# A change to a kernel

A Trainium2 kernel in raw Bass. Each change is traced through the code before it is run; then its result is given, and at the end why.

## The inputs

From the reference program:

~~~python
D_MODEL = 1024
BATCH = 1
SEQ = 256
DEPTH = 1
ATTN_HEADS = 6
ATTN_HEAD_DIM = 64
ATTN_WIDTH = ATTN_HEADS * ATTN_HEAD_DIM
MOBA_BLOCK = 256
MOBA_TOPK = 3
MOBA_QUERY_CHUNK = 64
SSD_HEADS = 6
SSD_HEAD_DIM = 64
SSD_WIDTH = SSD_HEADS * SSD_HEAD_DIM
SSD_GROUPS = 2
SSD_STATE = 128
SSD_CONV = 4
SSD_CHUNK = 128
XBC_WIDTH = SSD_WIDTH + 2 * SSD_GROUPS * SSD_STATE
POOL_WINDOWS = (2, 4, 8, 16)
POOL_GROUPS = len(POOL_WINDOWS)
POOL_GROUP_DIM = 64
POOL_WIDTH = POOL_GROUPS * POOL_GROUP_DIM
MIX_WIDTH = ATTN_WIDTH + SSD_WIDTH + POOL_WIDTH
IN_PROJ_WIDTH = 3 * ATTN_WIDTH + SSD_WIDTH + XBC_WIDTH + SSD_HEADS + POOL_WIDTH
FFN_HIDDEN = ((8 * D_MODEL // 3 + 255) // 256) * 256
NORM_EPS = 1e-6
NEG_INF = -1e30
CTX_LEN = 256
GRID_W = 64
N_HEADS = 8
HEAD_DIM = 64
D_ATTN = N_HEADS * 2 * HEAD_DIM
D_HYENA = D_MODEL
SHORT_CONV = 3
FILTER_EMB = 33
FILTER_ORDER = 64
DECAY_TARGET = 1e-2
FAST_DECAY_PCT = 0.3
SLOW_DECAY_PCT = 1.5
D_FF = 2816
ROPE_THETA = 10000.0
def setup_inputs(seed=0):
    out = dict(first_inputs(seed))
    for name, value in second_inputs(seed + 1).items():
        if name != "x":
            out[name + "_2"] = value
    return out
def setup_inputs(seed=0):
    import zlib
    import numpy as np
    out = dict(_drawn_inputs(seed))
    spreads = {}
    factors = {'conv_b': 3.688,
     'b_ada_2': 3.528,
     'norm_g_2': 4.758,
     'hy_conv_b_2': 8.0,
     'filt_b1_2': 6.502,
     'filt_b2_2': 5.885,
     'filt_b3_2': 4.794,
     'filt_freq_2': 8.0,
     'lambda_k1_2': 8.0,
     'subln_g_2': 8.0}
    for name, (base, spread) in spreads.items():
        noise = np.random.default_rng([zlib.crc32(name.encode()), seed]).standard_normal(out[name].shape)
        drawn = base * np.exp(spread * noise) if base else spread * noise
        out[name] = jnp.asarray(drawn.astype(out[name].dtype))
    for name, factor in factors.items():
        out[name] = (out[name] * factor).astype(out[name].dtype)
    return out
~~~

## The kernel

This version passes the check below. Parts that the changes do not touch are left out, as marked.

~~~python
from contextlib import ExitStack
import numpy as np
import concourse.bass as bass
from concourse import mybir
F32 = mybir.dt.float32
F32R = mybir.dt.float32r
ALU = mybir.AluOpType
ACT = mybir.ActivationFunctionType
AX = mybir.AxisListType
P = 128
D = 1024
KD = D // P
T = 256
FH = 2816
KH = FH // P
RAW = 5
HL = 3
# ... lines 18 to 97 left out
TURNS = {
# ... lines 99 to 120 left out
SHIFT3 = 126
NORMED3 = 14
OUT_PARTS = ((0, 0, 512), (0, 512, 512), (1, 0, 512), (1, 512, 256), (1, 768, 256))
PIECES = ((4, 0, 4, 0), (6, 0, 2, 1), (7, 2, 2, 1), (5, 4, 4, 0), (3, 4, 2, 1), (2, 6, 2, 1))
PIECES_OF_PAIR = (2, 3, 5, 6)
# ... lines 126 to 131 left out
def since(kind, m):
    turns = list(TURNS[kind])
    return sum(TURNS[kind][t] for t in turns[:turns.index(m)])
# ... lines 135 to 137 left out
        self.k0, self.first, self.last, self.bank, self.oc = k0, first, last, bank, oc
# ... lines 139 to 155 left out
def plan():
    st = {"in1": stage_slabs("in1", N_IN1 - 1, banks=(0, 1))}
    for x in st["in1"]:
        x.j += 1
        x.bank = IN_BANKS[x.j]
# ... lines 161 to 172 left out
        st[name] = stage_slabs(name, banks=(0, 1))
    for name in ("hy_out", "da_out"):
        st[name] = stage_slabs(name)
    st["o2"] = row_slabs_of("o2", KD)
    st["up3"] = stage_slabs("up3", 2 * KH, cols=T + 2)
    for x in st["up3"][NORMED3:]:
        x.cols = 2 * T
    st["down3"] = row_slabs_of("down3", KH)
    work = []
    for name in ("in1", "out1", "up1", "down1", "up2", "down2"):
# ... lines 183 to 185 left out
    for name in ("k2", "v2") + WOVEN + ("da_out", "o2", "up3", "down3"):
        work += st[name]
    rides = {}
    for n in range(12):
        rides["up1", 3 * n + 5] = [n]
# ... lines 191 to 193 left out
    for j in range(3, 43):
        more = 1 if n < N_BOTH else 2
        rides["up2", j] = list(range(n, n + more))
        n += more
    uses, ring, w = [0] * 8, [], 0
    for s, x in enumerate(work):
# ... lines 200 to 208 left out
        else:
            x.use = uses[x.bank]
# ... lines 211 to 216 left out
def build(nc, d, out):
    st, work, ring = plan()
    with ExitStack() as ctx:
        def keep(name, shape, dt=F32):
            return ctx.enter_context(nc.sbuf_tensor(name, shape, dt))
        def place(at, name, shape, dt=F32):
            with ExitStack() as held:
                if at:
                    held.enter_context(nc.sbuf_tensor(f"below_{name}", [P, at // 4], F32))
                return held.enter_context(nc.sbuf_tensor(name, shape, dt))
        names = {}
        def sem(name):
            if name not in names:
                names[name] = ctx.enter_context(nc.semaphore(name))
            return names[name]
        KB = 1024
        xin = place(0, "xin", [P, KD, T])
        xr = keep("xr", [P, 2, D])
        ctxT = place(0, "ctxT", [P, KD, T])
        ut = place(0, "ut", [P, KD, T])
        xc = keep("xc", [P, 2, D])
        con = keep("con", [P, NCON])
        par = keep("par", [P, NPAR - FIRST])
        mod = keep("mod", [P, 9 * KD, 2])
        gmod = keep("gmod", [P, 9, KD])
        small = keep("small", [P, 256])
        cols8 = keep("cols8", [P, 4, KD])
        idle = keep("idle", [P, 16])
        gain_mem = nc.dram_tensor("gain_mem", (6 * KD, P), F32).ap()
        ygc1 = place(0, "ygc1", [P, 512])
        rinv = keep("rinv", [P, T])
        rtmp = keep("rtmp", [P, T])
        raw = keep("raw", [P, RAW, D])
        hi = keep("hi", [P, HL, D], F32R)
# ... lines 251 to 260 stand in the diff
        vtok = place(29 * KB, "vtok", [P, 2, 384])
        prob = place(32 * KB, "prob", [P, 2, 2, 384])
        pT = place(38 * KB, "pT", [P, 2, 2, 384])
        rcount = place(44 * KB, "rcount_s", [P, 2, T])
        poolw = place(46 * KB, "poolw", [P, 2, P])
        seg = place(47 * KB, "seg", [P, 12, P])
# ... lines 267 to 277 left out
        sq = place(84 * KB, "sq", [P, KD, T])
# ... lines 279 to 282 left out
        H = place(0, "H", [P, 2, KH, 2, T], F32R)
        sg = place(88 * KB, "sg", [P, 2, 2 * T])
        cvec = place(92 * KB, "cvec", [P, KD, T])
        sqc = place(44 * KB, "sqc", [P, KD, T])
# ... lines 287 to 290 left out
        ric = place(66 * KB, "ric", [P, T])
# ... lines 292 to 324 left out
        parts3 = place(52 * KB, "parts3", [P, 2, KD, T], F32R)
# ... lines 326 to 339 left out
        def yg_piece(tt, half):
            if tt < 2:
                return ygx[:, tt, 512 * half:512 * half + 512]
# ... lines 343 to 345 left out
        ps = ctx.enter_context(nc.psum_tensor("ps", [P, 8, 512], F32))
# ... lines 347 to 356 left out
        bank_free = [sem(f"bank_free{b}") for b in range(BANKS)]
        block = ctx.enter_context(nc.Block())
        PAIRS = {"up1": 0, "up2": KH, "up3": 2 * KH}
        STREAMS = ("x", "c")
        def hidden(x, q, half):
            return H[:, :, q, half, :] if x.name == "up2" else H[:, 0, q, half, :]
        def streams(ap):
            return ap.rearrange("p (s n) -> p s n", s=2)
        def gate_tile(x, q):
# ... lines 366 to 371 stand in the diff
            q = {"pre2": 0, "mod2": 3, "pre3": 6}[m[:4]]
            s = 1 if m[-1] == "c" else 0
            return mod[:, 8 * q + k, s:s + 1]
        def gain_of(m, k):
            row = ["pre2x", "pre2c", "post2x", "post2c", "mod2x", "mod2c", "post_mix2", "pre3",
                   "post3"].index(m)
# ... lines 378 to 405 left out
        def _(pool):
            pool.memset(wdt[:, :, :], 0.0).then_inc(sem("zeroed"), 1)
            pool.memset(ysq[:, 1:3, :], 0.0).then_inc(sem("zeroed"), 1)
            n = 0
            def step(ins):
                nonlocal n
# ... lines 412 to 424 stand in the diff
            pool.wait_ge(sem("nl"), since("nl", "mix1") + KD)
            pool.wait_ge(sem("sq"), since("sq", "mix1") + KD)
            pool.wait_ge(slab_used, 4)
            pool.dma_start(xr[:, :, :], d["x_rows"]).then_inc(sem("rows_landed"), 16)
            pool.wait_ge(slab_used, 6)
            pool.dma_start(row_ffn[:, :], d["norm_rows"][0:1, :].broadcast_to([P, D])).then_inc(sem("rows_landed"), 16)
# ... lines 431 to 436 left out
            for lvl in range(4):
                w, a, to = 1 << lvl, sums[lvl], sums[lvl + 1]
                if lvl == 2:
                    a = a[:, 1:2, :]
                step(pool.tensor_tensor(to[:, :, w:T], a[:, :, w:T], a[:, :, 0:T - w], ALU.add))
                step(pool.tensor_copy(to[:, :, 0:w], a[:, :, 0:w]))
            for g, s in enumerate((pools[0:64, 0, :], pools[64:128, 2, :], pools[0:64, 4, :],
# ... lines 444 to 446 left out
                pool.tensor_tensor(pools[h0:h0 + 64, tl, :], s, u1[h0:h0 + 64, POOL1 + tl, :],
                                   ALU.subtract).then_inc(sem("pool_in_ready"), 1)
            pool.dma_start(ctxT[:, :, :], d["ctx"]).then_inc(sem("ctx_landed"), 16)
            def times_row(x, b, to, row, m):
                w = slice(b % 2 * 512, b % 2 * 512 + 512)
                pool.wait_ge(bank_free[b], x.uses[b] + 1)
                pool.tensor_tensor(to[:, b // 2, w], xr[:, b // 2, w], row[:, w], ALU.mult)\
                    .then_inc(sem("xg_pool"), 1)
            pool.wait_ge(sem("rows_landed"), 32)
            for b in range(2):
                times_row(st["out1"][-1], b, xgr, row_ffn, "ffn1")
            pool.wait_ge(sem("nl"), since("nl", "ffn1") + TURNS["nl"]["ffn1"])
# ... lines 459 to 465 stand in the diff
                pool.dma_start(gain_mem[rows, :], gain_cols[0:rows.stop - rows.start, :])\
                    .then_inc(sem("gain_rows_landed"), 16)
                pool.wait_ge(sem("gain_rows_landed"), landed)
            gain_out(1, slice(0, KD), 16)
            pool.dma_start(row_pre2[:, :], gain_flat[0:D].unsqueeze(0).broadcast_to([P, D]))\
                .then_inc(sem("gain_rows_landed"), 16)
            pool.wait_ge(sem("xg"), since("xg", "pre2c") + KD)
# ... lines 473 to 494 left out
            pool.wait_ge(slab_used, st["up2"][-1].s + 1)
            pool.wait_ge(sem("hl_done"), 2 * KH)
# ... lines 497 to 514 left out
            for m, k in enumerate((kre, kim)):
                for half in range(2):
# ... lines 517 to 519 left out
                    step(pool.tensor_tensor(odd, even, odd, ALU.subtract))
                    pool.tensor_copy(even, spare).then_inc(sem("kernel_folded"), 1)
                    pool.wait_ge(sem("kernel_folded"), 2 * m + half + 1)
            for x in st["hy_v"]:
                pool.wait_ge(bank_free[x.bank], x.use + 1)
                pool.tensor_tensor(u[:, x.j, :], u[:, x.j, :], cvt[:, x.j % 4, :], ALU.mult)\
                    .then_inc(sem("u_ready"), 1)
            for g in range(4):
# ... lines 528 to 531 left out
                pool.tensor_tensor(halves(proj, ft, half), yt[:, 0:2, :], yt[:, 2:4, :], ALU.subtract)\
# ... lines 533 to 535 left out
                if ft:
                    pool.wait_ge(sem("re_summed"), g + 1)
                    pool.wait_ge(sem("yf_ready"), g + 1)
                    for m, y in enumerate((proj, spec_im)):
# ... lines 540 to 542 left out
                        pool.tensor_tensor(high, low, high, ALU.subtract).then_inc(sem("folded"), 1)
# ... lines 544 to 553 left out
            pool.wait_ge(sem("nl"), since("nl", "pre3") + TURNS["nl"]["pre3"])
            pool.wait_ge(sem("rinv"), since("rinv", "rows2") + TURNS["rinv"]["rows2"])
            for pair in range(4):
                w = slice(2 * pair, 2 * pair + 2)
                step(pool.tensor_tensor(xn3[:, w, :], nh[:, w, x_].bitcast(F32), nl[:, w, x_].bitcast(F32), ALU.add))
                pool.tensor_tensor(xn3[:, w, :], xn3[:, w, :], rinv[:, :].unsqueeze(1).broadcast_to([P, 2, T]),
                                   ALU.mult).then_inc(sem("xg_pool"), 1)
        @block.scalar
        def _(act):
            act.dma_start(first[:, :], d["params"][:, 0:FIRST]).then_inc(sem("par_landed"), 16)
            def split(s):
                if s >= len(work):
                    return
                x = work[s]
                r, h, n = x.g % RAW, s % HL, x.kt * P
                act.wait_ge(raw_landed[r], 16 * (x.g // RAW) + 16)
                if s >= HL:
                    act.wait_ge(slab_used, s - HL + 1)
                act.activation(hi[:, h, 0:n], raw[:, r, 0:n], ACT.Copy).then_inc(hi_done, 1)
            def prime(n, func):
                act.activation(idle[:, n:n + 1], cc("one"), func)
            def got(x):
# ... lines 576 to 597 stand in the diff
                        split(x.s + HL)
                    act.wait_ge(slab_used, x.s + 1)
                    if q >= 2:
                        act.wait_ge(sem("hl_done"), base + q - 1)
                    act.activation(sg[:, q % 2, 0:x.cols], got(x), ACT.Silu)\
                       .then_inc(bank_free[x.bank], 1)
                    if q:
                        split(x.s + HL)
                else:
                    split(x.s + HL)
                    act.wait_ge(bank_free[x.bank], x.use + 1)
                    act.activation(hidden(x, q, 0), gate_tile(x, q), ACT.Copy).then_inc(sem("hh_done"), 1)
            def feed(name):
                prime(1, ACT.Silu)
                for x in st[name]:
                    up(x)
                    if name == "up3" and 4 <= x.j < 4 + KD:
                        k = x.j - 4
                        act.wait_ge(sem("xg_pool"), 6 + k // 2 + 1)
                        act.activation(parts3[:, 0, k, :], xn3[:, k, :], ACT.Identity, bias=shift_of("pre3", k))\
                           .then_inc(sem("nh"), 1)
            def rounded(m, src, k, cols):
                act.wait_ge(sem("xg"), since("xg", m) + k + 1)
                act.activation(nh[:, k, cols], src[:, k, :], ACT.Identity, bias=shift_of(m, k)).then_inc(sem("nh"), 1)
            def row_square(m, n, col, src, to=None):
                if n >= (2 if to is None else 1):
                    act.wait_ge(sem("sq"), since("sq", m) + n - (1 if to is None else 0))
                act.activation(squares[:, n % 2, :] if to is None else to, src, ACT.Square,
                               accum_out=small[:, col:col + 1]).then_inc(sem("sq"), 1)
            def row_root(m, n, parts, squared, col, part, to):
                act.wait_ge(sem("acc"), since("acc", m) + parts)
                act.wait_ge(sem("sq"), since("sq", m) + squared)
                act.activation(small[:, to:to + 1], small[:, col:col + 1], ACT.Sqrt,
                               scale=1.0 / D, bias=small[:, part:part + 1]).then_inc(sem("root"), 1)
# ... lines 632 to 636 left out
            def pieces_rounded(m, between):
                if m == "pre3":
                    act.wait_ge(slab_used, st["o2"][-1].s + 1)
                    act.activation(nh[:, :, T:T + 2], mod[:, 6 * KD:7 * KD, 0:1].broadcast_to([P, KD, 2]), ACT.Copy)\
                       .then_inc(sem("nh"), 1)
# ... lines 642 to 645 left out
                       .then_inc(sem("nh"), 1)
                    if between and n == 1:
                        between()
            def square(m, k, src, scale=1.0):
                act.activation(sq[:, k, :], src, ACT.Square, scale=scale).then_inc(sem("sq"), 1)
            def root(m, to=None, src=None, bias="eps"):
                act.wait_ge(sem("stat"), since("stat", m) + TURNS["stat"][m])
                act.activation(rtmp[:, :] if to is None else to, ps[:, STAT, 0:T] if src is None else src,
                               ACT.Sqrt, scale=1.0 / D, bias=cc(bias)).then_inc(sem("root"), 1)
# ... lines 655 to 657 left out
            for k in range(KD):
# ... lines 659 to 661 left out
                   .then_inc(sem("nh"), 1)
                if k == 3:
# ... lines 664 to 666 left out
                    act.activation(hi[:, 0, 0:512], raw[:, 0, 0:512], ACT.Copy).then_inc(sem("hi_half"), 1)
                    act.activation(hi[:, 0, 512:D], raw[:, 0, 512:D], ACT.Copy).then_inc(hi_done, 1)
# ... lines 669 to 675 left out
            def exps(t):
                for qt, (a, b) in enumerate(((0, 128), (128, 384))):
                    act.wait_ge(sem("nmax_ready"), 2 * t + qt + 1)
                    for h in range(2):
                        o = 4 * t + 2 * qt + h
                        act.activation(prob[:, t % 2, h, a:b], prob[:, t % 2, h, a:b], ACT.Exp,
                                       bias=small[:, 2 + o:3 + o], accum_out=small[:, 14 + o:15 + o])\
# ... lines 683 to 694 left out
            for x in st["in1"]:
# ... lines 696 to 763 left out
                if p == 17:
                    act.wait_ge(sem("ystat_ready"), 1)
                    act.activation(yroot[:, :, :], streams(ps[:, 5, :]), ACT.Sqrt, scale=1.0 / 192,
                                   bias=cc("eps")).then_inc(sem("root_ready"), 1)
# ... lines 768 to 808 left out
            for x in st["up1"]:
# ... lines 810 to 815 left out
                if 20 <= x.j < 36 and x.j % 2 == 0:
                    k = (x.j - 20) // 2
                    act.activation(sqc[:, k, :], ctxT[:, k, :], ACT.Square).then_inc(sem("sq"), 1)
# ... lines 819 to 860 left out
            for k in range(KD):
                act.wait_ge(sem("piece_made"), since("piece_made", "pre2x") + k // 2 + 1)
                act.activation(nh[:, k, x_], ps[:, 4 + k // 2, k % 2 * T:k % 2 * T + T], ACT.Identity,
                               bias=shift_of("pre2x", k)).then_inc(sem("nh"), 1)
            for tt in range(2):
                row_root("pre2x", 2 + tt, 3 + tt, 4 * tt + 3, SQX + 2 * tt + 1, PARTX + 2 + tt, ROOTX + 2 + tt)
            for b in range(4):
                act.wait_ge(sem("rinv"), since("rinv", "pre2x") + 3 + b // 2)
# ... lines 869 to 883 left out
            def normed_rows(tt, to):
                act.wait_ge(sem("rinv"), since("rinv", "post2") + NORMS2.index((1, tt)) + 1)
# ... lines 886 to 888 left out
            def operand_pair(m, n, pairs, bank, cols):
                k0, gap = pairs[n]
                act.wait_ge(sem("piece_made"), since("piece_made", m) + n + 1)
                for j in range(2):
                    k = k0 + gap * j
                    act.activation(xv[:, k, :], ps[:, bank, j * T:j * T + T], ACT.Identity, scale=gain_of(m, k),
                                   bias=shift_of(m, k)).then_inc(sem("xg"), 1)
                act.wait_ge(sem("xg"), since("xg", m) + 2 * n + 2)
                act.activation(nh[:, k0:k0 + gap + 1:gap, cols], xv[:, k0:k0 + gap + 1:gap, :], ACT.Copy)\
                   .then_inc(sem("nh"), 1)
# ... lines 899 to 1019 left out
            for name in WOVEN:
                for x in st[name]:
# ... lines 1022 to 1049 left out
                    if p in (32, 33):
                        o = KD * (p - 32)
                        for y in st["gate_hy" if p == 32 else "gate_da"][-2:]:
                            act.wait_ge(bank_free[y.bank], y.use + 1)
# ... lines 1054 to 1058 left out
                    if p == 34:
                        act.wait_ge(sem("oss_ready"), 2 * HEADS2)
                        act.activation(small[:, 208:224], small[:, 192:208], ACT.Sqrt, scale=1.0 / P,
                                       bias=cc("eps")).then_inc(sem("root_ready"), 1)
# ... lines 1063 to 1088 left out
            pieces_rounded("pre3", None)
# ... lines 1090 to 1095 left out
            feed("up3")
# ... lines 1097 to 1109 left out
        def _(dve):
# ... lines 1111 to 1131 left out
            def split(s):
                if s >= len(work):
                    return
                x = work[s]
                for m, g in x.chunks:
                    modulation(m, g)
                r, h, w = x.g % RAW, s % HL, x.kt * P
                dve.wait_ge(hi_done, s + 1)
                dve.tensor_tensor(lo[:, h, 0:w], raw[:, r, 0:w], hi[:, h, 0:w].bitcast(F32),
                                  ALU.subtract).then_inc(lo_done, 1)
            def got(x):
                return ps[:, x.bank, 0:x.cols]
            def up(x):
                q, base = x.j // 2, PAIRS[x.name]
                if x.name != "up2" and x.j == 0:
                    split(x.s + HL)
                    dve.wait_ge(sem("stat"), since("stat", {"up1": "ffn1", "up3": "pre3"}[x.name]) + 1)
# ... lines 1149 to 1167 stand in the diff
                    return
                if x.name != "up2" and x.j % 2 == 0:
                    dve.wait_ge(slab_used, x.s + 1)
                    if x.name == "up3":
                        step(dve.tensor_copy(small[:, SHIFT3 + q % 2:SHIFT3 + q % 2 + 1], ps[:, x.bank, T:T + 1]))
                    dve.tensor_tensor(sg[:, q % 2, 0:T], ps[:, x.bank, x_], rinv[:, :], ALU.mult)\
                       .then_inc(bank_free[x.bank], 1)
                if x.name == "up3" and x.j % 2:
                    dve.wait_ge(slab_used, x.s + 1)
                    t, b = sg[:, q % 2, T:2 * T], small[:, SHIFT3 + 2 + q % 2:SHIFT3 + 3 + q % 2]
                    step(dve.tensor_copy(b, ps[:, x.bank, T:T + 1]))
                    k = step(dve.tensor_tensor(t, ps[:, x.bank, x_], rinv[:, :], ALU.mult))
                    after(k)
                    dve.wait_ge(sem("gate_open"), KH + q + 1)
                    dve.scalar_tensor_tensor(sg[:, q % 2, x_], t, b, sg[:, q % 2, x_], ALU.add, ALU.mult)\
# ... lines 1183 to 1192 stand in the diff
                if x.name == "up2" or x.j:
                    split(x.s + HL)
                if x.j % 2:
                    dve.wait_ge(sem("hh_done"), base + q + 1)
                    dve.tensor_tensor(hidden(x, q, 1), gate_tile(x, q), hidden(x, q, 0).bitcast(F32),
                                      ALU.subtract).then_inc(sem("hl_done"), 1)
            def reciprocal(m, to, src):
                dve.wait_ge(sem("root"), since("root", m) + 1)
                dve.reciprocal(to, src).then_inc(sem("rinv"), 1)
            def remainder(m, src, k, cols):
                dve.wait_ge(sem("nh"), since("nh", m) + k + 1)
                dve.scalar_tensor_tensor(nl[:, k, cols], src[:, k, :], shift_of(m, k), nh[:, k, cols].bitcast(F32),
                                         ALU.add, ALU.subtract).then_inc(sem("nl"), 1)
            def part(m, col, squared, to):
                dve.wait_ge(sem("sq"), since("sq", m) + squared)
                dve.tensor_scalar(small[:, to:to + 1], small[:, col:col + 1], 1.0 / D, EPS,
                                  ALU.mult, ALU.add).then_inc(sem("acc"), 1)
            def row_inverse(m, n, col, to):
                dve.wait_ge(sem("root"), since("root", m) + n + 1)
                dve.reciprocal(small[:, to:to + 1], small[:, col:col + 1]).then_inc(sem("rinv"), 1)
# ... lines 1213 to 1226 left out
            def times_row(x, b, to, row):
                dve.wait_ge(bank_free[b], x.uses[b] + 1)
                dve.tensor_tensor(piece(to, b), piece(xr, b), row[:, b % 2 * 512:b % 2 * 512 + 512], ALU.mult)\
                   .then_inc(sem("xg"), 1)
            def diagonal(m, n, tt, col):
                dve.wait_ge(sem("rinv"), since("rinv", m) + n)
                dve.tensor_scalar(diag[:, tt, :], ident, small[:, col:col + 1], None, ALU.mult)\
                   .then_inc(sem("diag_ready"), 1)
            def piece_remainders(m):
                first = since("nh", m)
                if m == "pre3":
                    first += 1
                    dve.wait_ge(sem("nh"), first)
                    dve.tensor_tensor(nl[:, :, T:T + 2], mod[:, 6 * KD:7 * KD, 0:1].broadcast_to([P, KD, 2]),
                                      nh[:, :, T:T + 2].bitcast(F32), ALU.subtract).then_inc(sem("nl"), 1)
                for n, (bank, k0, kn, tt) in enumerate(PIECES):
                    tk = slice(tt * P, tt * P + P)
                    dve.wait_ge(sem("nh"), first + n + 1)
                    dve.tensor_tensor(nl[:, k0:k0 + kn, tk],
                                      ps[:, bank, 0:kn * P].rearrange("p (k n) -> p k n", k=kn),
                                      nh[:, k0:k0 + kn, tk].bitcast(F32), ALU.subtract).then_inc(sem("nl"), 1)
            def gains(rows):
                for row, q, s, g, kind in rows:
                    k = step(dve.scalar_tensor_tensor(
                        gmod[:, row, :], mod[:, 8 * q:8 * q + 8, s], {"scale": 1.0, "half": 0.5, "gate": 1.0}[kind],
# ... lines 1252 to 1259 left out
            for k in range(KD):
                if k % 4 == 0:
                    dve.wait_ge(sem(f"x_landed{k // 4}"), 16)
                dve.wait_ge(sem("nh"), since("nh", "mix1") + k + 1)
                dve.scalar_tensor_tensor(nl[:, k, x_], xin[:, k, :], pc("norm_mix", k),
                                         nh[:, k, x_].bitcast(F32), ALU.mult, ALU.subtract)\
                   .then_inc(sem("nl"), 1)
                if k == 3:
                    for made, done, w in ((sem("hi_half"), sem("lo_half"), slice(0, 512)),
                                          (hi_done, lo_done, slice(512, D))):
                        dve.wait_ge(made, 1)
                        dve.tensor_tensor(lo[:, 0, w], raw[:, 0, w], hi[:, 0, w].bitcast(F32), ALU.subtract)\
# ... lines 1272 to 1274 left out
            for m in range(1, 4):
                dve.wait_ge(sem("sq"), since("sq", "mix1") + 2 * m + 2)
# ... lines 1277 to 1287 left out
            def take_in(x):
                dve.wait_ge(slab_used, x.s + 1)
                dve.tensor_tensor(u1[:, x.j, :], got(x), rinv[:, :], ALU.mult).then_inc(sem("u1_done"), 1)
# ... lines 1291 to 1329 left out
            def segments(j0, j1):
                for j in range(j0, j1):
                    ch, h = j // 6, j % 6
                    dve.scalar_tensor_tensor(seg[:, j, :], ps[:, (2, 3, 6)[j // 4], (j % 4) * P:(j % 4) * P + P],
                                             small[:, 40 + 6 * ch + h:41 + 6 * ch + h], cc("maskT", P),
                                             ALU.subtract, ALU.add).then_inc(sem("seg_ready"), 1)
            for x in st["in1"]:
# ... lines 1337 to 1351 left out
                if p == 1:
                    split(x.s + HL)
                    reciprocal("mix1", rinv[:, :], rtmp[:, :])
                    dve.wait_ge(sem("rinv"), since("rinv", "mix1") + 1)
# ... lines 1356 to 1440 left out
                if p == 18:
                    for t in range(3):
# ... lines 1443 to 1445 left out
                        dve.tensor_tensor(nl[:, 3 + t, c_], yssd[:, t, :], nh[:, 3 + t, c_].bitcast(F32),
                                          ALU.subtract).then_inc(sem("ymix_lo"), 1)
                if p == 19:
                    dve.wait_ge(sem("pool_hi"), 2)
                    for t in range(2):
                        dve.scalar_tensor_tensor(nl[:, 6 + t, c_], ps[:, 5, t * T:t * T + T],
                                                 pc("pool_scale", t), nh[:, 6 + t, c_].bitcast(F32),
                                                 ALU.mult, ALU.subtract).then_inc(sem("pool_lo"), 1)
# ... lines 1454 to 1498 left out
            for x in st["down1"][:-2]:
# ... lines 1500 to 1502 left out
                if x.j == 6:
# ... lines 1504 to 1510 left out
                    dve.wait_ge(sem("rinv"), since("rinv", "pre2c") + 1)
                if 10 <= x.j < 18:
                    k = x.j - 10
                    dve.scalar_tensor_tensor(xgc[:, k, :], ctxT[:, k, :], gain_of("pre2c", k), ric[:, :],
                                             ALU.mult, ALU.mult).then_inc(sem("xg"), 1)
# ... lines 1516 to 1525 left out
            def both_parts(tt):
                dve.wait_ge(sem("sq"), since("sq", "pre2x") + 4 * tt + 3)
# ... lines 1528 to 1531 left out
                dve.scalar_tensor_tensor(p, t, EPS / D, p, ALU.mult, ALU.add).then_inc(sem("acc"), 1)
            def normed_gain(b):
                dve.wait_ge(sem("rinv"), since("rinv", "pre2x") + b // 2 + 1)
# ... lines 1535 to 1554 left out
            for k in range(KD):
                dve.wait_ge(sem("nh"), since("nh", "pre2x") + (k | 1) + 1)
                dve.scalar_tensor_tensor(nl[:, k, x_], ps[:, 4 + k // 2, k % 2 * T:k % 2 * T + T],
                                         shift_of("pre2x", k), nh[:, k, x_].bitcast(F32), ALU.add, ALU.subtract)\
                   .then_inc(sem("nl"), 1)
# ... lines 1560 to 1590 left out
            def output2(tt, half):
                n = SQUARES2.index((0, tt, half))
                dve.wait_ge(sem("sq"), since("sq", "post2") + n + 1)
# ... lines 1594 to 1596 left out
            def residual2(tt):
                n = NORMS2.index((0, tt))
                row_inverse("post2", n, ROOTY + tt, INVY + tt)
                dve.wait_ge(sem("rinv"), since("rinv", "post2") + n + 1)
# ... lines 1601 to 1609 left out
            def pair_remainder(m, n, pairs, cols):
                k0, gap = pairs[n]
                dve.wait_ge(sem("nh"), since("nh", m) + n + 1)
                dve.tensor_tensor(nl[:, k0:k0 + gap + 1:gap, cols], xv[:, k0:k0 + gap + 1:gap, :],
                                  nh[:, k0:k0 + gap + 1:gap, cols].bitcast(F32), ALU.subtract).then_inc(sem("nl"), 1)
# ... lines 1615 to 1668 left out
            def outer_taps(x, to, k):
# ... lines 1670 to 1674 left out
                dve.scalar_tensor_tensor(to[:, 0:T - 1], ps[:, x.bank, 1:T], pc("hy_w", 48 + j),
                                         to[:, 0:T - 1], ALU.mult, ALU.add).then_inc(bank_free[x.bank], 1)
            def rotated(x):
                base = 0 if x.name == "q2" else 8
# ... lines 1679 to 1686 left out
                dve.wait_ge(sem("rot_part"), base + x.j + 1)
                dve.tensor_tensor(part, part, rope[:, 1, :], ALU.mult).then_inc(sem("rot_sin"), 1)
                dve.wait_ge(sem("rot_sin"), base + x.j + 1)
                to = kT if x.name == "k2" else qT
                dve.wait_ge(bank_free[x.bank], x.use + 1)
                dve.tensor_tensor(to[:, x.j, x_], same, part, ALU.add).then_inc(sem("rot_done"), 1)
# ... lines 1693 to 1789 left out
            for name in WOVEN:
                for x in st[name]:
# ... lines 1792 to 1818 left out
                    if p in (28, 30):
                        w = slice(2 * p - 56, 2 * p - 52)
                        dve.wait_ge(sem("yhy_hi"), 1)
                        dve.tensor_tensor(nl[:, w, c_], x0[:, w, :], nh[:, w, c_].bitcast(F32),
                                          ALU.subtract).then_inc(sem("yhy_lo"), 1)
# ... lines 1824 to 1832 left out
            def t_remainder(j):
                dve.wait_ge(sem("t_hi"), j + 1)
                dve.tensor_tensor(nl[:, j, c_], tT[:, j, :], nh[:, j, c_].bitcast(F32),
                                  ALU.subtract).then_inc(sem("t_lo"), 1)
            dve.wait_ge(sem("gates_ready"), 2)
            for x in st["da_out"]:
# ... lines 1839 to 1841 left out
                dve.wait_ge(bank_free[x.bank], x.use + 1)
                y = st["hy_out"][x.j]
                dve.wait_ge(bank_free[y.bank], y.use + 1)
# ... lines 1845 to 1850 left out
            def gained(m, b, row, squared):
                dve.wait_ge(sem("sq"), since("sq", m) + squared)
                dve.tensor_tensor(piece(yg, b), ps[:, b, :], gain_rows[:, row, b % 2 * 512:b % 2 * 512 + 512],
                                  ALU.mult).then_inc(bank_free[b], 1)
            def added_row(m, b, n, use):
                dve.wait_ge(sem("rinv"), since("rinv", m) + n % 4 + 1)
                dve.wait_ge(bank_free[b], use)
# ... lines 1858 to 1890 left out
            for x in st["up3"]:
                up(x)
                if 5 <= x.j < 5 + KD:
                    k = x.j - 5
                    dve.wait_ge(sem("nh"), since("nh", "norm3") + k + 1)
                    dve.scalar_tensor_tensor(parts3[:, 1, k, :], xn3[:, k, :], shift_of("pre3", k),
                                             parts3[:, 0, k, :].bitcast(F32), ALU.add, ALU.subtract)\
                       .then_inc(sem("nl"), 1)
# ... lines 1899 to 1914 left out
        def _(pe):
            mm = nc.tensor.matmul
            def begin(x):
                pe.wait_ge(lo_done, x.s + 1)
                if x.first and x.use:
                    pe.wait_ge(bank_free[x.bank], x.use)
            def products(x, k, x_hi, x_lo, first, last):
                h, wk, o = x.s % HL, slice(k * P, k * P + P), ps[:, x.bank, 0:x.cols]
# ... lines 1923 to 1927 left out
            def dense(x, cols=x_, ready=None, between=None, order=tuple(range(KD))):
                begin(x)
                for n, k in enumerate(order):
                    if between and n == KD - 1:
                        between()
                    if ready in TURNS["nl"]:
                        if n % 2 == 0:
                            pe.wait_ge(sem("nl"), since("nl", ready) + n // 2 + 1)
# ... lines 1936 to 1939 left out
            def half_product(x, k, cols):
                h, wk, o = x.s % HL, slice(k * P, k * P + P), ps[:, x.bank, cols]
# ... lines 1942 to 1944 left out
            def dense_token_major(x):
                h, c = x.s % HL, x.j % 4
                pe.wait_ge(lo_done, x.s + 1)
                for tt in range(4):
# ... lines 1949 to 1951 left out
                    for k in range(2):
                        wk, kk = slice(k * 512, k * 512 + 512), 2 * c + k
                        mm(ps[:, tt, :], nh[:, kk, tk], hi[:, h, wk], start=kk == 0, stop=False)
                        mm(ps[:, tt, :], nh[:, kk, tk], lo[:, h, wk], start=False, stop=False)
                        m = mm(ps[:, tt, :], nl[:, kk, tk], hi[:, h, wk], start=False, stop=kk == KD - 1)
# ... lines 1957 to 1959 left out
            def bank_products(x, b, operand):
                tt, h, w = b // 2, x.s % HL, slice(b % 2 * 512, b % 2 * 512 + 512)
                x_hi, x_lo = operand(x.k0, tt)
                mm(ps[:, b, :], x_hi, hi[:, h, w], start=x.first, stop=False)
                mm(ps[:, b, :], x_hi, lo[:, h, w], start=False, stop=False)
                return mm(ps[:, b, :], x_lo, hi[:, h, w], start=False, stop=x.last)
            def half_products(x, tt, operand):
                h = x.s % HL
                for j in range(2):
                    x_hi, x_lo = operand(x.k0 + j, tt)
                    w = slice(512 * j, 512 * j + 512)
                    mm(ps[:, tt, :], x_hi, hi[:, h, w], start=x.first and j == 0, stop=False)
                    mm(ps[:, tt, :], x_hi, lo[:, h, w], start=False, stop=False)
                    o = mm(ps[:, tt, :], x_lo, hi[:, h, w], start=False, stop=x.last and j == 1)
                return o
            def row_slab(x, operand, ready=None, put=bank_products, free=None):
# ... lines 1976 to 1978 left out
                for b in range(4):
                    if free:
                        free(b)
                    elif x.first and x.uses[b]:
# ... lines 1983 to 2007 left out
            def normed(cols):
                def operand(k, tt):
                    tk = slice(cols.start + tt * P, cols.start + tt * P + P)
                    return nh[:, k, tk], nl[:, k, tk]
                return operand
            def hidden_ready(name):
                return lambda k: pe.wait_ge(sem("hl_done"), PAIRS[name] + k + 1)
            def turned_rows(m, gains, pooled, tail):
                for n, (bank, k0, kn, tt) in enumerate(PIECES):
                    if m == "pre3" and n < 2:
# ... lines 2018 to 2027 left out
                    o.then_inc(sem("piece_made"), 1)
            def inverse_rows(diags):
                pe.wait_ge(sem("diag_ready"), diags + 2)
                for tt in range(2):
                    o = mm(ps[:, 7, tt * P:tt * P + P], ones, diag[:, tt, :], start=True, stop=True)
                o.then_inc(sem("stat"), 1)
# ... lines 2034 to 2054 stand in the diff
            def gathered(m, acc, o):
                pe.wait_ge(sem("acc"), since("acc", m) + TURNS["acc"][m])
                return mm(o, ones, acc, start=True, stop=TURNS["acc"][m] == 7)
            SUM1 = ps[:, STAT, 0:T]
            def scores(t):
                if t:
# ... lines 2061 to 2108 left out
            def first_slab(x):
# ... lines 2110 to 2112 left out
                for half in range(2):
# ... lines 2114 to 2120 left out
                    for k in range(4 * half, 4 * half + 4):
                        wk = slice(k * P, k * P + P)
                        pe.wait_ge(sem("nl"), since("nl", "mix1") + k + 1)
                        mm(o, hi[:, 0, wk], nh[:, k, x_], start=k == 0, stop=False)
                        mm(o, hi[:, 0, wk], nl[:, k, x_], start=False, stop=False)
# ... lines 2126 to 2129 left out
                    for k in range(4 * half, 4 * half + 4):
                        m = mm(o, lo[:, 0, k * P:k * P + P], nh[:, k, x_], start=False, stop=k == KD - 1)
                m.then_inc(slab_used, 1)
            for x in st["in1"]:
# ... lines 2134 to 2145 left out
                if p == 2:
# ... lines 2147 to 2152 left out
                    mm(SUM1, ones, sq[:, 1, :], start=False, stop=True).then_inc(sem("stat"), 1)
# ... lines 2154 to 2276 left out
            for x in fed(st["up1"], "ffn1"):
                if x.j == 1:
                    inverse_rows(0)
                if x.j == 40:
                    gathered("pre2c", ric[:, :], ps[:, 5, 0:T]).then_inc(sem("stat"), 1)
# ... lines 2282 to 2291 left out
            for x in st["down1"][:-2]:
                row_slab(x, hidden_rows(0), hidden_ready("up1"))
                if x.j in (3, 6, 9):
                    if x.j == 3:
                        pe.wait_ge(sem("root"), since("root", "pre2c") + 1)
# ... lines 2297 to 2312 left out
            pe.wait_ge(sem("nl"), since("nl", "pre2c") + KD)
# ... lines 2314 to 2324 left out
            for n, k in LACED:
                if n == 0:
                    pe.wait_ge(sem("nl"), since("nl", "pre2x") + k + 1)
# ... lines 2328 to 2380 left out
            def hidden_ready2(k):
                pe.wait_ge(sem("hl_done"), PAIRS["up2"] + k + 2)
# ... lines 2383 to 2532 left out
def tiles(v):
    return v.reshape(-1, P).T
def kernel(**inputs):
# ... lines 2536 to 2577 left out
    arrays = dict(
# ... lines 2579 to 2584 left out
        up2=pair_slabs(g["w_ff_in_2"][0, 0]), down2=(g["w_ff_out_2"][0, 0].reshape(KH // 2, 2, P, 2, 512)
                                                     .transpose(3, 0, 2, 1, 4).reshape(KH, P, D)),
        up3=pair_slabs(g["w_ff_in_2"][0, 1]), down3=g["w_ff_out_2"][0, 1].reshape(KH, P, D),
# ... lines 2588 to 2597 left out
~~~

## The check

Each version is built for the chip and then run in the instruction-level simulator with its race detector on. The run must end, and the outputs must be finite and agree with the reference within bounds. A version can fail by a data race, a semaphore race, a deadlock, NaN or inf, wrong values, a read of memory that it has not written, or a refusal by the build. The simulator fills memory that was never written with NaN and refuses most reads of bytes that still belong to an earlier tile.

## Change 1, to the kernel above

~~~diff
--- before.py
+++ after.py
@@ -251,10 +251,10 @@
         lo = keep("lo", [P, HL, D], F32R)
         hsd = place(0, "hsd", [P, 2, 2 * D])
         spec_im = place(0, "spec_im", [P, KD, 2 * T])
-        nl = keep("nl", [P, KD, 2 * T], F32R)
+        parts = keep("parts", [P, 2, KD, 2 * T], F32R)
+        nl, nh = parts[:, 0], parts[:, 1]
         proj = place(0, "proj", [P, KD, 2 * T])
         ygx = place(0, "ygx", [P, 2, D])
-        nh = keep("nh", [P, KD, 2 * T], F32R)
         x_, c_ = slice(0, T), slice(T, 2 * T)
         u1 = place(0, "u1", [P, N_IN1, T])
         cT = place(22 * KB, "cT", [P, 7, T])
@@ -366,6 +366,8 @@
             return streams(sg[:, q % 2, :]) if x.name == "up2" else sg[:, q % 2, 0:T]
         def normed3(x):
             return x.name == "up3" and x.j >= NORMED3
+        def side_by_side(x):
+            return x.name == "up1" or normed3(x)
         def left_of(x):
             return sg[:, x.j // 2 % 2, x.j % 2 * T:x.j % 2 * T + T]
         def shift_of(m, k):
@@ -412,13 +414,12 @@
                 n += 1
                 ins.then_inc(sem("pool_step"), 1)
                 pool.wait_ge(sem("pool_step"), n)
-            def gather(m, tiles, to, per=1):
-                for k in range(1, TURNS["acc"][m] + 1):
-                    pool.wait_ge(sem("sq"), since("sq", m) + per * (k + 1))
-                    if k > 1:
-                        pool.wait_ge(sem("acc"), since("acc", m) + k - 1)
-                    pool.tensor_tensor(to, tiles(0) if k == 1 else to, tiles(k), ALU.add)\
-                        .then_inc(sem("acc"), 1)
+            def gather(m, tiles, to, k, per=1):
+                pool.wait_ge(sem("sq"), since("sq", m) + per * (k + 1))
+                if k > 1:
+                    pool.wait_ge(sem("acc"), since("acc", m) + k - 1)
+                pool.tensor_tensor(to, tiles(0) if k == 1 else to, tiles(k), ALU.add)\
+                    .then_inc(sem("acc"), 1)
             pool.wait_ge(slab_used, 2)
             pool.dma_start(cvec[:, :, :], d["cvec"]).then_inc(sem("c_landed"), 16)
             pool.wait_ge(sem("nh"), since("nh", "mix1") + KD)
@@ -459,7 +460,17 @@
             pool.dma_start(zT[:, :], d["filt_z"]).then_inc(sem("z_landed"), 16)
             pool.wait_ge(sem("rows_landed"), 32)
             pool.dma_start(row_final[:, :], d["norm_rows"][1:2, :].broadcast_to([P, D])).then_inc(sem("rows_landed"), 16)
-            gather("pre2c", lambda k: sqc[:, k, :], ric[:, :])
+            pool.wait_ge(sem("rinv"), since("rinv", "ffn1") + TURNS["rinv"]["ffn1"])
+            for q in range(KH):
+                g = st["up1"][2 * q]
+                gate = sg[:, q % 2, 0:T]
+                pool.wait_ge(bank_free[g.bank], g.use + 1)
+                pool.tensor_tensor(gate, gate, rinv[:, :], ALU.mult).then_inc(sem("gate_scaled"), 1)
+                pool.wait_ge(sem("hh_done"), q + 1)
+                pool.tensor_tensor(hidden(g, q, 1), gate, hidden(g, q, 0).bitcast(F32), ALU.subtract)\
+                    .then_inc(sem("hl_done"), 1)
+                if 11 <= q < 11 + TURNS["acc"]["pre2c"]:
+                    gather("pre2c", lambda k: sqc[:, k, :], ric[:, :], q - 10)
             gain_flat = gain_mem.rearrange("a p -> (a p)")
             def gain_out(n, rows, landed):
                 pool.wait_ge(sem("rows_copied"), n)
@@ -576,22 +587,25 @@
                 return ps[:, x.bank, 0:x.cols]
             def up(x):
                 q, base = x.j // 2, PAIRS[x.name]
-                if normed3(x):
-                    if x.j % 2 == 0:
+                if side_by_side(x):
+                    if x.j % 2 == 0 and base + q > 1:
                         act.wait_ge(sem("hl_done"), base + q - 1)
                     act.wait_ge(slab_used, x.s + 1)
                     act.activation(left_of(x), ps[:, x.bank, 0:T], ACT.Copy).then_inc(sem("left_taken"), 1)
                     split(x.s + HL)
-                    act.wait_ge(bank_free[x.bank], x.use + 1)
+                    if x.name == "up1" and x.j % 2 == 0:
+                        act.wait_ge(sem("gate_scaled"), q + 1)
+                    else:
+                        act.wait_ge(bank_free[x.bank], x.use + 1)
                     if x.j % 2 == 0:
                         act.activation(sg[:, q % 2, 0:T], sg[:, q % 2, 0:T], ACT.Silu).then_inc(sem("gate_open"), 1)
                     else:
                         act.activation(hidden(x, q, 0), gate_tile(x, q), ACT.Copy).then_inc(sem("hh_done"), 1)
-                elif x.name != "up2" and x.j % 2 == 0:
+                elif x.name == "up3" and x.j % 2 == 0:
                     split(x.s + HL)
                     act.wait_ge(bank_free[x.bank], x.use + 1)
                     act.activation(sg[:, q % 2, 0:T], sg[:, q % 2, 0:T], ACT.Silu,
-                                   bias=0.0 if x.name == "up1" else small[:, SHIFT3 + q % 2:SHIFT3 + q % 2 + 1])\
+                                   bias=small[:, SHIFT3 + q % 2:SHIFT3 + q % 2 + 1])\
                        .then_inc(sem("gate_open"), 1)
                 elif x.j % 2 == 0:
                     if not q:
@@ -1149,19 +1163,20 @@
                     dve.tensor_copy(rinv[:, :], ps[:, 7, 0:T]).then_inc(sem("rinv"), 1)
                     m = {"up1": "ffn1", "up3": "rows2"}[x.name]
                     dve.wait_ge(sem("rinv"), since("rinv", m) + TURNS["rinv"][m])
-                if normed3(x):
-                    dve.wait_ge(sem("left_taken"), x.j - NORMED3 + 1)
+                if side_by_side(x):
+                    dve.wait_ge(sem("left_taken"), x.j + 1 if x.name == "up1" else 2 * KH + x.j - NORMED3 + 1)
                     o = dve.tensor_tensor(left_of(x), ps[:, x.bank, T:2 * T], left_of(x), ALU.add)
                     if x.j % 2 == 0:
                         o.then_inc(bank_free[x.bank], 1)
                     else:
                         k = step(o)
-                        dve.wait_ge(sem("gate_open"), KH + q + 1)
+                        dve.wait_ge(sem("gate_open"), (0 if x.name == "up1" else KH) + q + 1)
                         after(k)
                         dve.tensor_tensor(sg[:, q % 2, 0:T], sg[:, q % 2, 0:T], left_of(x), ALU.mult)\
                            .then_inc(bank_free[x.bank], 1)
-                    split(x.s + HL)
-                    if x.j % 2:
+                    if x.j:
+                        split(x.s + HL)
+                    if x.name == "up3" and x.j % 2:
                         dve.wait_ge(sem("hh_done"), base + q + 1)
                         dve.tensor_tensor(hidden(x, q, 1), gate_tile(x, q), hidden(x, q, 0).bitcast(F32),
                                           ALU.subtract).then_inc(sem("hl_done"), 1)
@@ -1183,10 +1198,7 @@
                        .then_inc(bank_free[x.bank], 1)
                 elif x.j % 2:
                     g = st[x.name][x.j - 1]
-                    if x.name == "up1":
-                        dve.wait_ge(sem("gate_open"), q + 1)
-                    else:
-                        dve.wait_ge(bank_free[g.bank], g.use + 1)
+                    dve.wait_ge(bank_free[g.bank], g.use + 1)
                     dve.wait_ge(slab_used, x.s + 1)
                     dve.tensor_tensor(sg[:, q % 2, 0:x.cols], sg[:, q % 2, 0:x.cols], got(x), ALU.mult)\
                        .then_inc(bank_free[x.bank], 1)
@@ -2034,21 +2046,24 @@
             def fed(st_up, m):
                 for x in st_up:
                     begin(x)
-                    if normed3(x):
-                        if x.j == NORMED3:
+                    if side_by_side(x):
+                        if x.j == NORMED3 and x.name == "up3":
                             pe.wait_ge(sem("nl"), since("nl", "norm3") + KD)
                         h = x.s % HL
+                        both, n = (parts3, 0) if x.name == "up3" else (parts, 1)
                         for k in range(KD):
                             wk = slice(k * P, k * P + P)
-                            mm(streams(ps[:, x.bank, :]), hi[:, h, wk], parts3[:, :, k, :], start=k == 0, stop=False)
-                            o = mm(ps[:, x.bank, 0:T], lo[:, h, wk], parts3[:, 0, k, :], start=False,
+                            if x.name == "up1" and x.j == 0 and k % 2 == 0:
+                                pe.wait_ge(sem("nl"), since("nl", m) + PIECES_OF_PAIR[k // 2])
+                            mm(streams(ps[:, x.bank, :]), hi[:, h, wk], both[:, :, k, 0:T], start=k == 0, stop=False)
+                            o = mm(ps[:, x.bank, n * T:n * T + T], lo[:, h, wk], both[:, n, k, 0:T], start=False,
                                    stop=k == KD - 1)
                         o.then_inc(slab_used, 1)
                         yield x
                         continue
                     for k in range(KD):
                         if x.j == 0 and k % 2 == 0:
-                            pe.wait_ge(sem("nl"), since("nl", m) + PIECES_OF_PAIR[k // 2] + (m == "pre3"))
+                            pe.wait_ge(sem("nl"), since("nl", m) + PIECES_OF_PAIR[k // 2] + 1)
                         o = products(x, k, nh[:, k, 0:x.cols], nl[:, k, 0:x.cols], k == 0, k == KD - 1)
                     o.then_inc(slab_used, 1)
                     yield x
~~~

### Trace

1. The hunks, in order.
   - Hunk 1: `nl` and `nh` become halves of one `parts` keep, and `proj`/`ygx` now come after that keep.
   - Hunk 2: `side_by_side` includes all of `up1`.
   - Hunk 3: `gather` does one k per call.
   - Hunk 4: Pool gains a 22-trip loop on `sg`, `rinv` and `H`, with `gate_scaled`, `hh_done`, `hl_done` and the gather inside.
   - Hunk 5: the ACT `up` path for `up1` uses `left_taken`, `gate_scaled` and `gate_open`.
   - Hunks 6 and 7: DVE `up` changes its `left_taken` and `gate_open` counts and drops its `up1` remainder.
   - Hunk 8: PE streams both halves of `parts` as 512 columns.

2. PE operands. For `up1`, `both, n = (parts, 1)`. The moving operand `both[:, :, k, 0:T]` has shape [P, 2, 256], index 0 being `nl` and index 1 `nh`. Columns 0:256 get hi·nl, and columns 256:512 get hi·nh plus lo·nh through `n * T:n * T + T`. Does the second matmul overwrite? The k=0 wide matmul has `start=True` over the whole bank, which fits one 2 KiB bank (512 fp32), and the later ones accumulate. ACT copies 0:T, and DVE adds `ps[:, x.bank, T:2 * T]`. The three products are all present, so the sum is right.

3. Readiness of `parts`. At j=0, k=0,2,4,6, PE waits `nl` at 2,3,5,6 through `PIECES_OF_PAIR`. Each `nl` piece follows its `nh` piece, so both halves are written by then. The old path's `+ (m == "pre3")` becomes `+ 1`. Only `up3` with j < 14 still reaches that line from the printed users, so the number is the same.

4. Gate chain at q=0. ACT copies to `sg[:,0,0:T]` (`left_taken` 1), DVE adds (`bank_free` g.use+1), Pool multiplies by `rinv` (`gate_scaled` 1), ACT applies Silu (`gate_open` 1). For j=1 ACT copies into T:2T (`left_taken` 2), DVE adds, `step(o)` and `after(k)` order the add, it waits `gate_open` 1 and multiplies. ACT then rounds (`hh_done` 1) and Pool subtracts (`hl_done` 1). No cycle appears. Pool reads only SBUF, so its operands are legal.

5. Reuse of `sg`. At q=2 ACT waits `hl_done` for 1, which is Pool's last read of slot 0. At q=21 it waits for 20, which is q=19's subtraction. At q=0 and q=1 there is no wait, and `base + q > 1` says so. For `up1`, base is 0. This closes.

6. Counts. `left_taken` ends `up1` at 44, and `up3` waits `2 * KH + x.j - NORMED3 + 1`, so 45 at j=14. `gate_open` gets 22 from `up1`, and `up3` waits KH+q+1. `hl_done` gets 22 from Pool. DVE's `up2` increments come after `down1`, whose `hidden_ready("up1")` waits for k+1 up to 22, so the two writers do not mix.

7. Gather. At q=11, k=1 needs two squares. ACT squares at j=20 and j=22, while Pool has already waited `hh_done` 12, which belongs to j=23. At q=17, k=7 needs the square of j=34, likewise before `hh_done` 18. The addition of `acc` turns stays serial.

8. Addresses in hunk 1. `place(at, ...)` enters a filler and the tensor inside a local `ExitStack`, then releases both, so a `place(0)` tensor shares bytes with whatever is allocated next. Before, `proj` (8·512·4 = 16 KiB) and `ygx` (2·1024·4 = 8 KiB) stood just before `nh = keep(...)`, so they were overlays of `nh`. `hsd` and `spec_im` still precede the keep, so they still overlay `parts[:, 0]`. But `proj = place(0, ...)` and `ygx = place(0, ...)` now follow `parts`. The next allocations from that base are `u1 = place(0)`, `cT = place(22 * KB)` and later `H = place(0)`. The overlay has therefore moved: `proj` covers 0..16 KiB of the phase region, and `ygx` covers 0..8 KiB of it.

9. Is the phase region free when `ygx` is used? `H` is 2·22·2·256·4 = 88 KiB from the same base, so `H[:, 0, q]` is 2 KiB at 2q KiB. `yg_piece(tt, half)` for tt=0, half 0 is bytes 0..2047, which is `H[:, 0, 0]`. For tt=1, half 0 it is bytes 4096..6143, which is `H[:, 0, 2]`. `down2` is packed as two 512-column halves, each running over all 22 k, and `half_products` puts both halves in `ps[:, tt, :]`, banks 0 to 3. The first half must leave PSUM before the second reuses those banks, while the second half still needs q=0 and q=2. So evacuation into `ygx` destroys live hidden values. Previously it wrote `nh`, idle there.

10. Are the colliding accesses ordered? If each `bank_free` comes from the `ygx` write, PE's restart at that bank follows it, and those particular collisions are ordered overwrites giving wrong values. The exact lines of `output2` and `down2` are left out. The other users are wider. `residual2` works on `ygx` after `down2`, and `proj` is written by Pool, as in `halves(proj, ft, half)`, inside a region shared by the next phases' tensors. The waits there were written for a buffer inside `nh`. They guard `nh`'s readers and say nothing of tenants of 0..16 KiB, so a new tenant's load or write can meet the old one with no wait between. The Trainium skill's overview states that engines run in parallel and that unsynchronised access to one memory is a real hazard.

11. Weighing. The gate chain, counts and PE split hold. The moved overlay does not: `ygx` lands on live `H`, and `proj` on the phase region, with synchronisation made for other bytes. Wrong values follow even where waits happen to order the accesses. An unordered conflicting pair among these 8 and 16 KiB overlaps could be reported by the race detector during the run, before the output comparison. The forecast is a failure, most likely seen first as a data race, with wrong values second.

Verdict before the run: it fails with a data race (chance of passing: 4 in 100).

### Result

The version read memory that it had not written, or went out of bounds.

~~~text
RuntimeError: Attempt to read data for sbuf tensor H (id: 76) accessed memory that's potentially conflicting with
  - ygx (line 226, 
~~~

## Trying a fix

Steps 8 and 9 found it: the message's read is of `H`, and the owner of the conflicting bytes is `ygx`; the rest is cut. Both `ygx` and `proj` must lie on `nh`, now bytes 16 to 32 KiB of `parts`, so both are placed there before the keep.

~~~diff
--- before.py
+++ after.py
@@ -252,8 +252,8 @@
         hsd = place(0, "hsd", [P, 2, 2 * D])
         spec_im = place(0, "spec_im", [P, KD, 2 * T])
+        proj = place(16 * KB, "proj", [P, KD, 2 * T])
+        ygx = place(16 * KB, "ygx", [P, 2, D])
         parts = keep("parts", [P, 2, KD, 2 * T], F32R)
         nl, nh = parts[:, 0], parts[:, 1]
-        proj = place(0, "proj", [P, KD, 2 * T])
-        ygx = place(0, "ygx", [P, 2, D])
         x_, c_ = slice(0, T), slice(T, 2 * T)
         u1 = place(0, "u1", [P, N_IN1, T])
~~~

`nl` takes 8 · 512 · 4 bytes, 16 KiB, so offset `16 * KB` is where `nh` begins. `proj` fills it exactly and `ygx` takes its first 8 KiB, as before the change, with the waits made for those bytes. Space is unchanged, since `parts` holds the same 32 KiB. The remaining risk is a fault in a later phase that the stop hid, such as a count in `up3`; steps 5 and 6 recount those without a gap. Chance of passing: 88 in 100.

The patched version passed the check.

The run confirms that the fault is cured: `proj` and `ygx` lie on `nh` again, and the check ends clean. It was not run on a chip. No wait was added and nothing of the change is given up; `parts`, the Pool loop and the wide product all stay. They passed together, so no hunk is proven alone. That the waits were "made for those bytes" is a guess at left-out lines. The message names only `ygx`, and both placements were changed together, so no run shows that `proj` had to go back to `nh` too. Of the counts in `up3`, step 6 recounts only `left_taken` and `gate_open`; step 5 counts only `up1`, and neither recounts the wait of `up3` on `hl_done`, whose value the change leaves as it was.

## Why change 1 failed

The stated check decides the case: most reads of bytes that still belong to an earlier tile are refused, whatever waits order them, and the message shows that this one was. `place` releases its bytes at once, so only its offset and its position among the `keep` lines choose what it covers. Before the change, standing directly ahead of the `nh` keep put both tensors on the bytes of `nh`, clear of `H`. On a chip the overwritten bytes would be consumed as hidden values, so it would be harmed too (not run).

The trace in hindsight. Steps 8 and 9 found the cause. The cut message does not name the instruction that read `H`; that it belongs to the second half of `down2`, as step 9 has it, rests partly on left-out lines. Steps 10 and 11 lost the answer: step 10 granted that the collisions may be "ordered overwrites giving wrong values", and step 11 still put a data race first, on unordered pairs that it never exhibited, with wrong values second.

What was not consulted is the check's own text: the simulator "refuses most reads of bytes that still belong to an earlier tile". `ygx` and `H` are separate tensors, so even a perfectly ordered overwrite followed by a read is refused at that read, before any comparison of outputs. That made a refused read the forecast from step 9 alone.

Step 10's claim that the waits "guard `nh`'s readers" was general and named no unordered pair. In the patched version `proj` and `ygx` are back on `nh`, so the moved overlay behind that suspicion is gone.

To carry over. When a `keep` is merged or moved, check each `place` line beside it for which bytes it now covers. If a live tensor under another name is overwritten and then read before it is written again, this check refuses most such reads even when the accesses are ordered.
